# A change to a kernel

A Trainium2 kernel in raw Bass. Each change is traced through the code before it is run; then its result is given, and at the end why.

## The inputs

From the reference program:

~~~python
D_MODEL = 1024
BATCH = 1
SEQ = 1024
DEPTH = 1
CTX_LEN = 256
GRID_W = 64
D_MIX = D_MODEL
W_A = D_MIX // 4
W_B = D_MIX // 4
W_C = D_MIX // 4
W_D = D_MIX - W_A - W_B - W_C
MLSTM_HEADS = 4
MLSTM_HD = W_A // MLSTM_HEADS
MLSTM_CHUNK = 64
SGU_GROUPS = 4
SGU_GD = W_B // SGU_GROUPS
SGU_CHUNK = 128
CONV_WIDTH = 31
CONV_PAD = CONV_WIDTH // 2
S5_P = 16
S5_GROUPS = W_D // S5_P
S5_N = 64
D_FF = -(-8 * D_MODEL // (3 * 256)) * 256
ALPHA = (2 * DEPTH) ** 0.25
BETA = (8 * DEPTH) ** -0.25
LN_EPS = 1e-5
OFF_B = 4 * W_A + 4 * MLSTM_HEADS
OFF_C = OFF_B + 2 * W_B
OFF_D = OFF_C + 2 * W_C
P_IN = OFF_D + W_D
_first_inputs = first_inputs
_narrow_inputs = first_inputs
EPS = 1e-6
CONV_WIDTH_2 = 4
MIX_WIDTH = 2 * D_MODEL
ATT_HEAD_DIM = 64
ATT_WIDTH = MIX_WIDTH // 4
ATT_HEADS = ATT_WIDTH // ATT_HEAD_DIM
Q_BLOCK = 128
SSD_HEAD_DIM = 64
SSD_WIDTH = MIX_WIDTH // 2
SSD_HEADS = SSD_WIDTH // SSD_HEAD_DIM
SSD_GROUPS = 2
SSD_STATE = 128
SSD_CHUNK = 128
DT_MIN = 0.001
def setup_inputs(seed=0):
    out = dict(first_inputs(seed))
    for name, value in second_inputs(seed + 1).items():
        if name != "x":
            out[name + "_2"] = value
    return out
def setup_inputs(seed=0):
    import zlib
    import numpy as np
    out = dict(_drawn_inputs(seed))
    spreads = {}
    factors = {'s5_glu_b': 8.0,
     'norm_g_2': 6.458,
     'q_norm_g_2': 8.0,
     'k_norm_g_2': 8.0,
     'forget_b_2': 8.0,
     'ssd_conv_b_2': 64.0,
     'ssd_dt_bias_2': 2.919,
     'ssd_d_2': 200.0,
     'ssd_norm_g_2': 47.361,
     'lru_conv_b_2': 8.0,
     'lru_w_a_2': 6.585,
     'lru_b_a_2': 200.0,
     'lru_w_x_2': 3.319,
     'lru_b_x_2': 64.0}
    for name, (base, spread) in spreads.items():
        noise = np.random.default_rng([zlib.crc32(name.encode()), seed]).standard_normal(out[name].shape)
        drawn = base * np.exp(spread * noise) if base else spread * noise
        out[name] = jnp.asarray(drawn.astype(out[name].dtype))
    for name, factor in factors.items():
        out[name] = (out[name] * factor).astype(out[name].dtype)
    return out
~~~

## The kernel

This version passes the check below. Parts that the changes do not touch are left out, as marked.

~~~python
import math
from contextlib import ExitStack, contextmanager
import concourse.bass as bass
from concourse import mybir
P = 128
F32 = mybir.dt.float32
ALU = mybir.AluOpType
ACT = mybir.ActivationFunctionType
AX = mybir.AxisListType.X
PSB = 512
D = 1024
KT = D // P
T = 1024
NT = T // P
HALF = 512
# ... lines 16 to 19 left out
O_Q, O_K, O_V, O_O, O_G = 0, W_MIX, 2 * W_MIX, 3 * W_MIX, 4 * W_MIX
O_B = O_G + 4 * HEADS
O_C = O_B + 2 * W_MIX
# ... lines 23 to 35 left out
ATT_W, ATT_H, ATT_HD = 512, 8, 64
SSD_W, SSD_H, SSD_P, SSD_G, SSD_N, SSD_C = 1024, 16, 64, 2, 128, 128
# ... lines 38 to 40 left out
Q_OFF, K_OFF, V_OFF, ZA_OFF = 0, ATT_W, 2 * ATT_W, 3 * ATT_W
# ... lines 42 to 49 left out
MT = MIX_W // P
# ... lines 51 to 60 left out
    def view(self, at, *shape, parts=P):
        n = math.prod(shape)
        assert at + n <= self.size, (at, shape)
        if at < X0:
            assert at + n <= X0
            v = self.t[0:parts, at:at + n]
        else:
            v = self.work[0:parts, at - X0:at - X0 + n]
        if len(shape) == 2:
            v = v.rearrange("p (a b) -> p a b", b=shape[1])
        elif len(shape) == 3:
            v = v.rearrange("p (a b c) -> p a b c", b=shape[1], c=shape[2])
        return v
# ... lines 74 to 87 left out
SIZE = 52800
# ... lines 89 to 117 left out
        free = sorted(nc.released_uncleared_semaphores)
# ... lines 119 to 127 left out
def semaphores(nc, S, ctx, prefix, names):
    n = len(names.split())
    if S.group is None:
        clear_if_used_up(nc, n)
    used_semaphores[0] += n
    return Named({n: ctx.enter_context(nc.semaphore(f"{prefix}_{n}")) for n in names.split()})
# ... lines 134 to 160 left out
def rounded(nc, S, name, at, *shape):
    return nc.alloc_sbuf_tensor_at(name, [P, *shape], FR, offset=S.base + 4 * at)
def psum(nc, ctx, name, *shape):
    return ctx.enter_context(nc.psum_tensor(name, [P, *shape], F32))
def col(S, name, i=0, n=1, parts=slice(0, P)):
    at, _ = COL[name]
# ... lines 167 to 171 left out
        self.nc, self.S, self.chunks, self.ring, self.rows = nc, S, list(range(first, last)), ring, rows
# ... lines 173 to 212 left out
        at, _ = COL["b_mod"]
# ... lines 214 to 220 left out
        A = S.arena
        xtok = A.view(Z0, NT, D)
        ctok = A.view(Z0 + NT * D, NTC, D)
        rows = A.view(Z0 + 10 * D, 3, P)
# ... lines 225 to 324 left out
        self.engine, self.sem, self.n = engine, sem, 0
# ... lines 326 to 341 left out
    A = S.arena
# ... lines 343 to 347 left out
    rows = A.view(C0, N * P)[0:8, :]
    first = A.view(WR0 + 500, 1)[0:8, :]
# ... lines 350 to 476 left out
def stage_mlstm(nc, I, S):
    A = S.arena
# ... lines 479 to 485 left out
    W = A.view(z, 4, 4 * P)
    z += 4 * 4 * P
    sums = A.view(z, NT, 8 * V1)
# ... lines 489 to 497 left out
    part = (slice(0, 64), slice(64, 128))
    order = [NT, NT + 1] + list(range(NT))
    with memory(S) as ctx:
# ... lines 501 to 504 left out
        with block_of(nc, S) as block:
# ... lines 506 to 616 left out
            def _(dve):
# ... lines 618 to 623 left out
                for n in range(NT - 1):
                    for d in range(2):
                        i, to = (n, n + 1) if d == 0 else (NT - 1 - n, NT - 2 - n)
# ... lines 627 to 667 left out
                to = S.htok.rearrange("p i (a e) d -> p i a e d", e=2)
# ... lines 669 to 671 left out
    A = S.arena
# ... lines 673 to 729 left out
    A = S.arena
# ... lines 731 to 737 left out
    V.pw = [A.view(z + i * DT * 9, 9, DT) for i in range(2)]
# ... lines 739 to 744 left out
    V.T = [A.view(SV0, S5G, P), A.view(X0 + V.N_CA, S5G, P)]
# ... lines 746 to 756 left out
def stage_front(nc, I, S):
    V = s5_views(S)
    A = S.arena
    DT, NS = 2 * KT, S5CC + S5C
    w = I["w_in"].rearrange("l (k p) n -> p (l k) n", p=P)
    tiles = [8, 9, 10, 11, 6, 7, 4, 5, 2, 3, 0, 1]
    first = [O_Q, O_Q + P, O_K, O_K + P, O_O, O_O + P, O_B, O_B + P] + [O_C + i * P for i in range(4)]
# ... lines 764 to 772 left out
        jobs.append((lambda k, tok=tok: S.hT[:, k, tok], lambda k: wt[:, k, 272:528], P, 256, "sv", i))
    for i in range(NT):
        tok = slice(i * P, (i + 1) * P)
        jobs.append((lambda k, tok=tok: S.hT[:, k, tok], lambda k: wt[:, k, 0:272], P, 272, "vg", i))
    for i in range(NTC):
        tok = slice(i * P, (i + 1) * P)
        jobs.append((lambda k, tok=tok: S.ctxT[:, k, tok], lambda k: wt[:, k, 0:272], P, 272, "vg", NT + i))
    for j in range(S5L):
        jobs.append((lambda k, j=j: S.hT[:, k, j::S5L], lambda k: wd[:, k, :], P, 256, "s5", j))
    for j in range(S5L):
        jobs.append((lambda k, j=j: S.ctxT[:, k, j::S5L], lambda k: wd[:, k, :], S5CC, 256, "s5c", j))
    for i in range(NTC):
        tok = slice(i * P, (i + 1) * P)
        jobs.append((lambda k, tok=tok: S.ctxT[:, k, tok], lambda k: wk[:, k, :], P, W_MIX, "kc", i))
# ... lines 787 to 789 left out
    at = SV0
    br = [A.view(at + i * 128, KT, S5P) for i in range(2)]
    crow = [A.view(at + 256 + i * P, P) for i in range(2)]
# ... lines 793 to 802 left out
    G, GD = 4, 64
# ... lines 804 to 812 left out
    with memory(S) as ctx:
# ... lines 814 to 822 left out
        cut = [slice(0, HALF), slice(HALF, T)]
        gated_bank = lambda q: pt[:, :] if q == 2 else pa[:, q % 3, :]
        with block_of(nc, S) as block:
# ... lines 826 to 862 left out
            def _(pe):
# ... lines 864 to 873 left out
                def job(n):
                    sta, mov, rows, cols, kind, _ = jobs[n]
# ... lines 876 to 886 left out
                def impulses():
                    pe.wait_ge(p.ca, 1)
                    for d in range(2):
                        for b in range(4):
# ... lines 891 to 893 left out
                            for i in range(4):
                                gr = 8 * (b // 2) + 2 * i + b % 2
                                part, t = slice(64 * (gr % 2), 64 * (gr % 2) + 64), d * KT + gr // 2
# ... lines 897 to 1048 left out
            def _(dve):
                step = Chain(dve, p.dve)
                def rate_powers():
# ... lines 1052 to 1072 left out
                    pw = lambda a, b: tuple(v[:, a:b, :] for v in V.pw)
# ... lines 1074 to 1249 left out
def stage_s5(nc, I, S):
    V = s5_views(S)
    A = S.arena
# ... lines 1253 to 1262 left out
    rows = [A.view(H0 + 6 * T + i * HALF, HALF)[0:2, :] for i in range(2)]
# ... lines 1264 to 1266 left out
    with memory(S) as ctx:
# ... lines 1268 to 1270 left out
        pv = psum(nc, ctx, "s6_v", 2, PSB)
        po = psum(nc, ctx, "s6_o", 2, PSB)
        pm = psum(nc, ctx, "s6_m", PSB)
        pt = psum(nc, ctx, "s6_t", PSB)
        with block_of(nc, S) as block:
# ... lines 1276 to 1290 left out
            def _(pe):
# ... lines 1292 to 1327 left out
                for b in range(4):
                    if b >= 2:
                        pe.wait_ge(s.gelu, b - 1)
                    for i in range(4):
                        g = 8 * (b // 2) + 2 * i + b % 2
                        o = po[:, b % 2, i * P:(i + 1) * P]
                        part = slice(64 * (g % 2), 64 * (g % 2) + 64)
                        pe.matmul(o, V.UT[:, g, S5CC:NS], K[:, g, :], start=True, stop=False)
                        for d in range(2):
                            t = d * KT + g // 2
                            first = S5P if d == 0 else 0
# ... lines 1339 to 1419 left out
    A = S.arena
# ... lines 1421 to 1463 left out
def stage_back(nc, I, S):
    here = lambda name, at, *shape: nc.alloc_sbuf_tensor_at(name, [P, *shape], F32, offset=S.base + 4 * at)
    h_part = S.first_half
    at = X0 + TILE8
# ... lines 1468 to 1480 left out
    gate = here("gate", at + 4 * HALF, 2, HALF)
# ... lines 1482 to 1489 left out
    cut = [slice(0, HALF), slice(HALF, T)]
# ... lines 1491 to 1508 left out
    with ExitStack() as ctx:
# ... lines 1510 to 1514 left out
        po, pn = others[:, 0:2, :], others[:, 2:4, :]
        next_part = SsdProjection(nc, I, S, ctx, pi, others, [w_raw[:, i].rearrange("p k c -> p (k c)") for i in range(2)],
                                  s.lo, s.used, s.hid_lo, sent)
        with nc.Block() as block:
# ... lines 1519 to 1619 left out
            def _(act):
# ... lines 1621 to 1696 left out
                for half in range(2):
                    base = first_of(half)
# ... lines 1699 to 1744 left out
            def _(dve):
# ... lines 1746 to 1853 left out
                for half in range(2):
                    base = first_of(half)
# ... lines 1856 to 1936 left out
FX0 = FD0 + 256
# ... lines 1938 to 1941 left out
        self.part = rounded(nc, S, f"{name}_part", at + 2 * cap, slots, 2, cap)
# ... lines 1943 to 1953 left out
    A = S.arena
# ... lines 1955 to 1959 left out
class SsdProjection:
    QN, N_SC, N, CAP = 256, 12, 20, 1088
    def __init__(self, nc, I, S, ctx, ps, pt, raw, raw_taken, slot_taken, small_free, stored):
        self.nc, self.I, self.S, self.ps, self.pt, self.raw = nc, I, S, ps, pt, raw
        self.raw_taken, self.slot_taken, self.small_free, self.stored = raw_taken, slot_taken, small_free, stored
        A = S.arena
# ... lines 1966 to 1983 left out
    def part(self, n):
# ... lines 1985 to 2029 left out
    def tile(self, pe, n, h):
        s, S, u = self.s, self.S, self.unit(n, h)
# ... lines 2032 to 2034 left out
        part = [self.part_of(n, a, KT, P) for a in range(2)]
# ... lines 2036 to 2043 left out
        s, S, ps, pt = self.s, self.S, self.ps, self.pt
# ... lines 2045 to 2138 left out
        nc, S, s, V = self.nc, self.S, self.s, self.V
        taps = lambda m, k: col(S, "ssd_conv_w_2", 12 * k + m)
        step = Chain(dve, s.dve)
# ... lines 2142 to 2176 left out
def stage_lru(nc, I, S):
    A = S.arena
    w = I["w_in_2"].rearrange("l (k p) n -> p (l k) n", p=P)
    xc, r, g, m2 = (A.view(Z0 + i * 4 * T, 4, T) for i in range(4))
    W = Pieces(nc, S, "lj", Z0 + 16 * T, 4, T)
# ... lines 2182 to 2188 left out
    with memory(S) as ctx:
# ... lines 2190 to 2194 left out
        with block_of(nc, S) as block:
# ... lines 2196 to 2212 left out
            def _(pe):
                def tile(n):
                    pe.wait_ge(s.lo, n + 1)
                    part = [W.part_of(n, a, KT, P) for a in range(2)]
# ... lines 2217 to 2228 left out
                for n in range(16):
                    gate, m, h = n // 8, (n // 2) % 4, n % 2
# ... lines 2231 to 2239 left out
            def _(act):
# ... lines 2241 to 2268 left out
                for n in range(16):
                    gate, m, h = n // 8, (n // 2) % 4, n % 2
                    act.wait_ge(s.mm, n + 1)
                    nc.scalar.activation((r, g)[gate][:, m, h * HALF:(h + 1) * HALF], pg[:, n % 4, :], ACT.Sigmoid,
                                         bias=col(S, ("lru_b_a_2", "lru_b_x_2")[gate], m)).then_inc(s.gates, 1)
# ... lines 2274 to 2290 left out
            def _(dve):
# ... lines 2292 to 2304 left out
                dve.wait_ge(s.exped, 2)
# ... lines 2306 to 2309 left out
                for n in range(4):
                    lo(n + 2)
                    dve.wait_ge(s.free, 2 * n + 2)
# ... lines 2313 to 2338 left out
                for m in range(4):
                    dve.wait_ge(s.free, 10 + 2 * m)
                    nc.vector.tensor_tensor(m2[:, m, :], m2[:, m, :], z[m], ALU.mult).then_inc(s.mixed, 1)
def stage_project_att(nc, I, S):
    A = S.arena
# ... lines 2344 to 2346 left out
    W = Pieces(nc, S, "aj", VB0 + 6 * T, 4, 4 * FW)
    qk = A.view(QK0, 8, T)
    za = A.view(ZA0, 4, T)
# ... lines 2350 to 2356 left out
    one = A.view(C0 + T, T)[0:ATT_H, :]
    halves = [1, 0]
    first = [m * P for m in range(8)] + [ZA_OFF + m * P for m in range(4)]
# ... lines 2360 to 2364 left out
    with memory(S) as ctx:
        s = semaphores(nc, S, ctx, "aj", "r0 r1 hi lo done free bias act exped dve logs rows one squared mean eps root")
        ps = psum(nc, ctx, "aj_ps", 4, PSB)
        pm = psum(nc, ctx, "aj_m", 2, PSB)
        pr = psum(nc, ctx, "aj_r", 2, PSB)
        raw = (s.r0, s.r1)
        with block_of(nc, S) as block:
            @block.sync
            def _(sp):
                for n in range(N):
                    if n >= 2:
                        sp.wait_ge(s.lo, n - 1)
                    if n < 4:
# ... lines 2378 to 2381 left out
                        if n < 2:
                            sp.dma_start(dst[:, :, VN:], w[:, rows, F_OFF:F_OFF + ATT_H]).then_inc(raw[n % 2], 16)
# ... lines 2384 to 2386 left out
                    if n == 1:
                        sp.dma_start(fb, I["forget_b_2"].broadcast_to([P, ATT_H])).then_inc(s.bias, 16)
            @block.tensor
            def _(pe):
# ... lines 2391 to 2397 left out
                for x in range(2):
                    n = 2 * x
                    pe.wait_ge(s.lo, n + 2)
                    for i in range(NT):
                        u = NT * x + i
                        if u >= 4:
                            pe.wait_ge(s.free, u - 3)
# ... lines 2405 to 2410 left out
                for n in range(4, N):
                    m = n - 4
                    pe.wait_ge(s.lo, n + 1)
                    part = [W.part_of(n, a, KT, P) for a in range(2)]
                    for h in range(2):
                        u = U0 + 2 * m + h
                        pe.wait_ge(s.free, u - 3)
# ... lines 2418 to 2430 left out
            def _(act):
# ... lines 2432 to 2441 left out
                for x in range(2):
                    for i in range(NT):
# ... lines 2444 to 2448 left out
                        nc.scalar.activation(v[:, i, 2 * c:2 * c + 2, 0:3:2, :],
                                             ps[:, u % 4, 0:VN].rearrange("p (a e d) -> p a e d", e=2, d=ATT_HD),
                                             ACT.Copy).then_inc(s.free, 1)
                    if x == 0:
# ... lines 2453 to 2455 left out
                        nc.scalar.activation(e, e, ACT.Exp).then_inc(s.exped, 1)
                        act.wait_ge(s.exped, 1)
                        nc.scalar.activation(ln, e, ACT.Ln, bias=1.0).then_inc(s.exped, 1)
                for m in range(12):
                    if m + 6 < N:
                        hi(m + 6)
                    for h in range(2):
                        u = U0 + 2 * m + h
                        act.wait_ge(s.done, u + 1)
                        if m < 8:
                            nc.scalar.activation(qk[:, m, h * HALF:(h + 1) * HALF], ps[:, u % 4, :], ACT.Copy)\
                                .then_inc(s.free, 1)
                        else:
                            nc.scalar.activation(za[:, m - 8, h * HALF:(h + 1) * HALF], ps[:, u % 4, :], ACT.Silu)\
                                .then_inc(s.free, 1)
                    if m < 8:
                        act.wait_ge(s.free, U0 + 2 * m + 2)
                        if m:
                            act.wait_ge(s.mean, m)
                        nc.scalar.activation(sq, qk[:, m, :], ACT.Square).then_inc(s.squared, 1)
# ... lines 2476 to 2478 left out
            def _(dve):
# ... lines 2480 to 2488 left out
                dve.wait_ge(s.free, NT)
                dve.wait_ge(s.bias, 16)
                step(nc.vector.tensor_tensor(f, f, fb.unsqueeze(1).broadcast_to([P, NT, ATT_H]), ALU.add))
                step(nc.vector.tensor_scalar(ww, f, -1.0, None, ALU.mult))
                nc.vector.tensor_tensor(e, ww, f, ALU.min).then_inc(s.act, 1)
                dve.wait_ge(s.exped, 2)
                log1p_tail(step, nc, e, ln, ww, ww)
                step(nc.vector.tensor_scalar(f, f, 0.0, None, ALU.min))
                nc.vector.tensor_tensor(ww, ww, f, ALU.subtract).then_inc(s.logs, 1)
                step(nc.vector.memset(one, 1.0))
                step(nc.vector.tensor_scalar(gq, col(S, "q_norm_g_2"), ATT_HD ** -0.5, None, ALU.mult))
                def divide(m):
                    dve.wait_ge(s.mean, m + 1)
                    nc.vector.tensor_scalar(rs[:, m % 2, :], pm[:, :, :].rearrange("p a b -> p (a b)"), EPS, None, ALU.add)\
                        .then_inc(s.eps, 1)
                    dve.wait_ge(s.root, m + 1)
                    step(nc.vector.reciprocal(rs[:, m % 2, :], rs[:, m % 2, :]))
                    g = gq if m < 4 else col(S, "k_norm_g_2")
                    step(nc.vector.scalar_tensor_tensor(out=qk[:, m, :], in0=qk[:, m, :], scalar=g, in1=rs[:, m % 2, :],
                                                        op0=ALU.mult, op1=ALU.mult))
                for m in range(12):
                    if m + 6 < N:
                        lo(m + 6)
                    if m == 2:
                        dve.wait_ge(s.rows, 1)
                        nc.vector.tensor_tensor_scan(S.crow, one, pr[0:ATT_H, :, :].rearrange("p a b -> p (a b)"), 0.0,
                                                     ALU.mult, ALU.add)
                    if 1 <= m <= 8:
                        divide(m - 1)
def stage_attention(nc, I, S):
    A = S.arena
    NP, G = ATT_H // 2, 4
    qk = A.view(QK0, 8, T)
# ... lines 2522 to 2544 stand in the diff
        p, g = halves[n]
        return [(p, i, c) for i in range(G * g, G * g + G) for c in range(g + 1)]
# ... lines 2547 to 2759 stand in the diff
                            if n >= 2:
                                dve.wait_ge(s.turned, n - 1)
                            xs = X[:, G * (n % 2):G * (n % 2) + G, :].rearrange("p i (e r) -> p i e r", e=2)
                            nc.vector.tensor_copy(xs[:, :, :, 0], hi32[:, n % 2, :, :])
                            nc.vector.tensor_tensor(xs[:, :, :, 1], nm[:, n % 2, :, :], hi32[:, n % 2, :, :],
# ... lines 2765 to 2780 stand in the diff
    zs = A.view(ZS0, NT, SSD_W)
    xt = A.view(XT0, NT, SSD_W)
    bt = A.view(BT0, NT, SSD_G * SSD_N)
    xc = A.view(XC0, 12, T)
    V = ssd_small(S)
    dt, adt, ea, ds, et, dsk = V.dt, V.adt, V.ea, V.ds, V.et, V.dsk
    at = XC0
    R = A.view(at, SSD_H, P)
# ... lines 2789 to 2796 left out
    mix = A.view(ZS0, NT, SSD_W)
    with memory(S) as ctx:
        s = semaphores(nc, S, ctx, "ss", "dve sent R G gm seg E M xdt xds Y off st_mm st upd y_ok sq ms root"
                                      " gated turned out n")
        pa = psum(nc, ctx, "ss_a", 4, PSB)
        pd = psum(nc, ctx, "ss_d", 2, PSB)
        po = psum(nc, ctx, "ss_o", 2, PSB)
        with block_of(nc, S) as block:
            @block.sync
            def _(sp):
                for c in range(NC):
                    sp.wait_ge(s.out, c + 1)
                    sp.dma_start(S.kept_mix[0][:, c * SSD_W:(c + 1) * SSD_W], mix[:, c, :]).then_inc(s.sent, 16)
# ... lines 2810 to 2846 left out
            def _(pe):
                def turn(c):
# ... lines 2849 to 2853 left out
                for c in range(NC):
# ... lines 2855 to 2860 left out
                    mm.then_inc(s.G, 1)
# ... lines 2862 to 2889 left out
            def _(dve):
# ... lines 2891 to 2900 left out
                for c in range(NC):
                    dve.wait_ge(s.G, c + 1)
# ... lines 2903 to 2942 left out
def stage_out(nc, I, S):
    A = S.arena
# ... lines 2945 to 2947 left out
    W = Pieces(nc, S, "fo", Z0 + 16 * T, 2, 2 * T)
# ... lines 2949 to 2960 left out
    order = list(range(4, 12)) + list(range(4)) + list(range(12, 16))
    with memory(S) as ctx:
        s = semaphores(nc, S, ctx, "fo", "r0 r1 hi lo lru mhi mlo done x0 x1 sum turned copied o0 o1")
# ... lines 2964 to 2966 left out
        with block_of(nc, S) as block:
# ... lines 2968 to 2990 left out
            def _(pe):
                def turn(n):
# ... lines 2993 to 2999 left out
                for n in range(KT):
                    pe.wait_ge(s.lo, n + 1)
                    part = [W.part_of(n, a, MT, P) for a in range(2)]
# ... lines 3003 to 3017 left out
            def _(act):
# ... lines 3019 to 3031 left out
                for n, q in enumerate(slots):
# ... lines 3033 to 3036 left out
                    nc.scalar.activation(HI[q // 4][:, q % 4, :], A.view(H0 + q * T, T), ACT.Copy).then_inc(s.mhi, 1)
# ... lines 3038 to 3044 left out
            def _(dve):
# ... lines 3046 to 3056 left out
                for n in range(KT):
# ... lines 3058 to 3060 left out
                    for h in range(2):
                        u = 2 * n + h
                        cut = slice(h * HALF, (h + 1) * HALF)
# ... lines 3064 to 3067 left out
def mixer_views(S):
    A = S.arena
    S.xT = A.view(X0, KT, T)
    S.ctxT = A.view(C0, KT, TC)
    S.z = A.view(Z0, Z_TILES, T)
    S.kct = A.view(KC0, NTC, W_MIX)
    S.vt = A.view(VT0, (NT + NTC) * HEADS, HD + 1)
    S.gates = A.view(GT0, NT + NTC, 16)
    S.sv = A.view(SV0, NT, W_MIX)
    S.u5 = A.view(U50, S5G, S5L, S5P)
    S.u5c = A.view(U5C0, S5G, S5L, S5P)
    S.htok = A.view(Z0 + 10 * T, NT * HEADS, HD).rearrange("p (i h) d -> p i h d", h=HEADS)
    S.crow = A.view(C0, T)[0:ATT_H, :]
def build(nc, I, out, upto=99, dumps=()):
    used_semaphores[0] = 0
    with ExitStack() as ctx:
        S = Views()
        S.group = None
        S.base = -(-nc.sbuf_base // 32) * 32
        arena = ctx.enter_context(nc.sbuf_tensor("arena", [P, X0], F32))
        A = S.arena = Arena(arena, SIZE)
        S.ident, S.ones, S.mean, S.t_le, S.t_ge, S.t_lt, S.t_gt, S.blk = (
            A.view(m, P) for m in (M_IDENT, M_ONES, M_MEAN, M_TLE, M_TGE, M_TLT, M_TGT, M_BLK))
        S.cols = A.view(M_COLS, N_COLS)
        S.mod = A.view(M_MOD, 48, 2)
        S.cs = A.view(M_CS, KT, 2)
        S.sc1 = A.view(M_SC1, KT, 2)
        S.sc2 = A.view(M_SC2, KT)
        S.x_w, S.x_b, S.h_w, S.h_b = (A.view(M_WX + 8 * i, KT) for i in range(4))
        S.hT = A.view(H0, KT, T)
        S.yT = S.hT
        S.a = A.view(M_SMALL, NT + NTC, 8)
        S.expn = A.view(M_SMALL + 80, NT, 8)
        S.u = A.view(M_SMALL + 144, NT + NTC, 8)
        S.w_in = A.view(M_SMALL + 224, NT, 8).rearrange("p i (e a d) -> p i e a d", e=2, a=2)
        S.floor = A.view(M_SMALL + 288, NT, 8).rearrange("p i (e a d) -> p i e a d", e=2, a=2)
        S.decay = A.view(M_SMALL + 352, NT, 4)
        S.M = [A.view(H0 + d * T, T)[0:8, :] for d in range(2)]
# ... lines 3106 to 3111 stand in the diff
        S.h2 = lambda part, k, at, n: S.first_half[:, part, k, at:at + n] if at < HALF else \
            S.second_half[:, k, part * HALF + at - HALF:part * HALF + at - HALF + n]
        n = 0
        for number, phase in enumerate(PHASES):
            with ExitStack() as memory_of_phase:
                A.work = memory_of_phase.enter_context(nc.sbuf_tensor(f"work_{number}", [P, SIZE - X0], F32))
                mixer_views(S)
                for stage in phase:
                    if n < upto:
                        stage(nc, I, S)
                    n += 1
                for i, (d, at, k) in enumerate(dumps):
# ... lines 3124 to 3132 left out
def kernel(**inputs):
# ... lines 3134 to 3138 left out
    for name, a in inputs.items():
        a = _np.ascontiguousarray(a)
        arrays[f"in_{name}"] = a
        args[name] = nc.dram_tensor(f"in_{name}", a.shape, F32, kind="ExternalInput").ap()
    out = nc.dram_tensor("out_0", _OUT, F32, kind="ExternalOutput").ap()
    build(nc, args, out)
    return _run(nc, [arrays], core_ids=[0]).results[0]["out_0"]
~~~

## The check

Each version is built for the chip and then run in the instruction-level simulator with its race detector on. The run must end, and the outputs must be finite and agree with the reference within bounds. A version can fail by a data race, a semaphore race, a deadlock, NaN or inf, wrong values, a read of memory that it has not written, or a refusal by the build. The simulator fills memory that was never written with NaN and refuses most reads of bytes that still belong to an earlier tile.

## Change 1, to the kernel above

~~~diff
--- before.py
+++ after.py
@@ -2522,23 +2522,29 @@
     v = A.view(VB0, NT * NP, VW).rearrange("p (i a) w -> p i a w", i=NT)
     za = A.view(ZA0, 4, T)
     mix = A.view(MA0, 4, T)
-    cb = A.view(FX0, 4, T)
-    cd = A.view(FX0 + 4 * T, 4, T)
+    qk_r = [rounded(nc, S, f"at_qk{m}", FX0 + m * T, T) for m in range(8)]
     PT = A.view(FX0 + 8 * T, 6, HALF)
-    assert FX0 + 11 * T <= SIZE
+    c_r = rounded(nc, S, "at_c", FX0 + 11 * T, T)
+    sm = A.view(FX0 + 12 * T, 2, HALF)
+    assert FX0 + 13 * T <= SIZE
     X = A.view(ML0, 2 * G, P)
     num = A.view(ML0 + T, 2, HALF)
     inv = A.view(ML0 + 2 * T, 2, HALF)
     MR = rounded(nc, S, "at_MR", ML0 + 3 * T, 2, HALF)
     at = C0 + T
     ones_r = rounded(nc, S, "at_ones", at, P)
-    hi = rounded(nc, S, "at_hi", at + 128, 2, G, 2)
+    ident_r = rounded(nc, S, "at_ident", at + 128, P)
+    late_r = rounded(nc, S, "at_late", at + 256, P)
+    early_r = rounded(nc, S, "at_early", at + 384, P)
+    pick_r = rounded(nc, S, "at_pick", at + 512, ATT_H)
+    hi = rounded(nc, S, "at_hi", at + 528, 2, G, 2)
     hi32 = hi[:, :, :, :].bitcast(F32)
-    no = A.view(at + 160, P)
-    ct = A.view(at + 288, NT, ATT_H)
-    mx = A.view(at + 352, 2 * G * 2, 3).rearrange("p (x i e) n -> p x i e n", x=2, e=2)
-    nm = A.view(at + 400, 2 * G, 2).rearrange("p (x i) e -> p x i e", x=2)
+    ct = A.view(at + 560, NT, ATT_H)
+    mx = A.view(at + 624, 2 * G * 2, 2).rearrange("p (x i e) n -> p x i e n", x=2, e=2)
+    nm = A.view(at + 656, 2 * G, 2).rearrange("p (x i) e -> p x i e", x=2)
+    r16 = A.view(at + 688, 2, 64)[0:16]
     part = (slice(0, 64), slice(64, 128))
+    rows = (slice(0, 40), slice(64, 104))
     halves = [(p, g) for p in range(NP) for g in range(2)]
     H = len(halves)
     def scores_of(n):
@@ -2547,213 +2553,228 @@
     def weights_of(n):
         p, g = halves[n]
         return [(p, g, j) for j in range(G * g + G)]
-    order = []
-    for n in range(H + 1):
-        first = []
-        if n < H:
-            if n % 2 == 0:
-                first += [("row", (halves[n][0], e)) for e in range(2)]
-            first += [("max", u) for u in scores_of(n)]
-        second = [("soft", u) for u in weights_of(n - 1)] if n else []
-        late = 2 if second else 0
-        a = b = 0
-        while a < len(first) or b < len(second):
-            if a < len(first) and (b >= len(second) - late or a * max(1, len(second) - late) <= b * len(first)):
-                order.append((n, *first[a]))
-                a += 1
-            else:
-                if a == len(first) and n < H and (a, b) != (0, 0) and ("turn", n) not in [(o[1], o[2]) for o in order]:
-                    order.append((n, "turn", n))
-                order.append((n - 1, *second[b]))
-                b += 1
-        if n < H and ("turn", n) not in [(o[1], o[2]) for o in order]:
-            order.append((n, "turn", n))
-    max_units = [u for n in range(H) for u in scores_of(n)]
+    order = [(0, "max", u) for u in scores_of(0)] + [(0, "turn", None)] + [(1, "max", u) for u in scores_of(1)]
+    for n in range(H):
+        ahead = scores_of(n + 2) if n + 2 < H else []
+        for b, u in enumerate(weights_of(n)):
+            order.append((n, "soft", u))
+            if b == 1 and n + 1 < H:
+                order.append((n + 1, "turn", None))
+            if ahead:
+                order.append((n + 2, "max", ahead[b]))
+    max_units = [(n, *u) for n, kind, u in order if kind == "max"]
     soft_units = [u for n in range(H) for u in weights_of(n)]
     nth_max = {u: k for k, u in enumerate(max_units)}
     nth_soft = {u: k for k, u in enumerate(soft_units)}
-    last_max = [nth_max[scores_of(n)[-1]] for n in range(H)]
     last_soft = [nth_soft[weights_of(n)[-1]] for n in range(H)]
     def key_width(i, c):
         return min(HALF, (i + 1) * P - c * HALF)
-    def key_parts(i, c):
-        w = key_width(i, c)
-        return (w, False) if (c + 1) * HALF <= i * P else (w - P, True)
+    def ends(i, c):
+        return (c + 1) * HALF > i * P
     def query_columns(g, j):
         return max(0, (j - G * g) * P)
     with memory(S) as ctx:
-        s = semaphores(nc, S, ctx, "at", "set ct ctc rows rowsc masked scores logits m hi x turned mr soft diag exped pv"
-                                         " num inv out back")
-        pr = psum(nc, ctx, "at_s", 2, PSB)
-        pw = psum(nc, ctx, "at_w", 4, PSB)
+        s = semaphores(nc, S, ctx, "at", "set ct ctc q_d q_a consts scores logits m hi x turned mr soft exped pv num sums to"
+                                         " fro0 fro1 rec away bcast zaed inv out back")
+        fro = (s.fro0, s.fro1)
+        pr = psum(nc, ctx, "at_s", 3, PSB)
+        pw = psum(nc, ctx, "at_w", 3, PSB)
         po = psum(nc, ctx, "at_o", 2, PSB)
+        banks, freed = {}, []
+        for n, kind, u in order:
+            if kind == "max":
+                k = nth_max[(n, *u)]
+                for e in range(2):
+                    banks[(n, u, e)] = len(freed)
+                    freed.append((s.logits, 2 * k + e + 1))
+            elif kind == "turn":
+                banks[(n, "turn")] = len(freed)
+                freed.append((s.mr, n + 1))
         with block_of(nc, S) as block:
             @block.sync
             def _(sp):
                 sp.dma_start(A.view(H0, TILE8), S.kept_mix[0]).then_inc(s.back, 16)
+                for n in range(H - 1):
+                    sp.wait_ge(s.sums, 2 * n + 2)
+                    for e in range(2):
+                        sp.dma_start(S.sums[0][n, e:e + 1, :], sm[64 - 64 * e:65 - 64 * e, n % 2, :]).then_inc(s.to, 16)
+                    sp.wait_ge(s.to, 32 * n + 32)
+                    if n >= 2:
+                        sp.wait_ge(s.away, 16 * n - 16)
+                    sp.dma_start(r16[:, n % 2, :], S.sums[0][n].rearrange("e (q s) -> (e q) s", s=64))\
+                        .then_inc(fro[n % 2], 16)
                 sp.wait_ge(s.back, 16)
             @block.tensor
             def _(pe):
                 for i in range(NT):
                     t = pe.transpose(po[:, 0, 8 * i:8 * i + 8], S.crow[:, i * P:(i + 1) * P], S.ident[0:8, 0:8])
                 t.then_inc(s.ct, 1)
+                def free(x):
+                    if x >= 3:
+                        pe.wait_ge(*freed[x - 3])
                 def values(k):
                     p, g, j = soft_units[k]
                     a = query_columns(g, j)
                     pe.wait_ge(s.exped, 2 * k + 2)
                     if j == 0 and p + g:
-                        pe.wait_ge(s.num, 4 * (2 * p + g))
+                        pe.wait_ge(s.num, 2 * (2 * p + g))
+                        pe.wait_ge(s.sums, 2 * (2 * p + g))
                     if k == 0:
                         pe.wait_ge(s.ctc, 1)
                     for e in range(2):
                         mm = pe.matmul(po[:, e, a:HALF], v[:, j, p, 64 * e:64 * e + 128], PT[:, 2 * (k % 3) + e, a:HALF],
                                        start=(j == 0), stop=(j == G * g + G - 1))
                     mm.then_inc(s.pv, 1)
+                pe.wait_ge(s.consts, 2)
+                pe.wait_ge(s.set, 1)
                 for n, kind, u in order:
-                    if kind == "row":
-                        p, e = u
-                        if p or e:
-                            pe.wait_ge(s.rowsc, 2 * p + e)
-                        if p and not e:
-                            pe.wait_ge(s.mr, 2 * p)
-                        for c in range(2):
-                            mm = pe.matmul(pr[:, c, :], S.ident[0:ATT_H, 2 * p + e:2 * p + e + 1].broadcast_to([ATT_H, P]),
-                                           S.crow[:, c * HALF:(c + 1) * HALF], start=True, stop=True)
-                        mm.then_inc(s.rows, 1)
-                    elif kind == "max":
+                    if kind == "max":
                         p, i, c = u
-                        k = nth_max[u]
                         w = key_width(i, c)
-                        pe.wait_ge(s.rowsc, 2 * p + 2)
-                        if k:
-                            pe.wait_ge(s.logits, k)
-                        if n and i % G == 0 and c == 0:
-                            pe.wait_ge(s.mr, n)
+                        if p < 2:
+                            pe.wait_ge(s.q_d, p + 1)
+                        pe.wait_ge(s.q_a, p + 1 if p < 2 else 2 * p)
+                        x = [banks[(n, u, e)] % 3 for e in range(2)]
                         for e in range(2):
-                            mm = pe.matmul(pr[:, e, 0:w], qk[part[e], p, i * P:(i + 1) * P],
-                                           qk[part[e], 4 + p, c * HALF:c * HALF + w], start=True, stop=True)
-                        mm.then_inc(s.scores, 1)
+                            free(banks[(n, u, e)])
+                            pe.matmul(pr[:, x[e], 0:w], qk_r[p][part[e], i * P:(i + 1) * P],
+                                      qk_r[4 + p][part[e], c * HALF:c * HALF + w], start=True, stop=False)
+                        for e in range(2):
+                            mm = pe.matmul(pr[:, x[e], 0:w], pick_r[rows[e], 2 * p + e:2 * p + e + 1].broadcast_to([40, P]),
+                                           c_r[rows[e], c * HALF:c * HALF + w], start=False, stop=not ends(i, c))
+                            if ends(i, c):
+                                mm = pe.matmul(pr[:, x[e], w - P:w], ident_r[:, :], late_r[:, :], start=False, stop=True)
+                            mm.then_inc(s.scores, 1)
                     elif kind == "turn":
                         pe.wait_ge(s.x, n + 1)
+                        free(banks[(n, "turn")])
                         for i in range(G):
-                            t = pe.transpose(pr[:, 0, i * P:(i + 1) * P], X[:, G * (n % 2) + i, :], S.ident)
+                            t = pe.transpose(pr[:, banks[(n, "turn")] % 3, i * P:(i + 1) * P], X[:, G * (n % 2) + i, :], S.ident)
                         t.then_inc(s.turned, 1)
                     else:
                         p, g, j = u
                         k = nth_soft[u]
                         a = query_columns(g, j)
-                        if k >= 2:
-                            pe.wait_ge(s.exped, 2 * k - 2)
+                        diagonal = j >= G * g
                         if j == 0:
                             pe.wait_ge(s.mr, n + 1)
-                        if k == 0:
-                            pe.wait_ge(s.set, 1)
+                        y = [(2 * k + e) % 3 for e in range(2)]
                         for e in range(2):
-                            pe.matmul(pw[:, 2 * (k % 2) + e, a:HALF], ones_r[part[e], :], MR[part[e], n % 2, a:HALF],
+                            if 2 * k + e >= 3:
+                                pe.wait_ge(s.exped, 2 * k + e - 2)
+                            pe.matmul(pw[:, y[e], a:HALF], ones_r[part[e], :], MR[part[e], n % 2, a:HALF],
                                       start=True, stop=False)
                         for e in range(2):
-                            mm = pe.matmul(pw[:, 2 * (k % 2) + e, a:HALF], qk[part[e], 4 + p, j * P:(j + 1) * P],
-                                           qk[part[e], p, g * HALF + a:(g + 1) * HALF], start=False, stop=True)
-                        mm.then_inc(s.soft, 1)
+                            mm = pe.matmul(pw[:, y[e], a:HALF], qk[part[e], 4 + p, j * P:(j + 1) * P],
+                                           qk[part[e], p, g * HALF + a:(g + 1) * HALF], start=False, stop=not diagonal)
+                            if not diagonal:
+                                mm.then_inc(s.soft, 1)
+                        if diagonal:
+                            for e in range(2):
+                                pe.matmul(pw[:, y[e], a:a + P], ident_r[:, :], early_r[:, :], start=False, stop=True)\
+                                    .then_inc(s.soft, 1)
                         if k:
                             values(k - 1)
                 values(len(soft_units) - 1)
             @block.scalar
             def _(act):
+                nc.scalar.activation(qk_r[4][:, :], qk[:, 4, :], ACT.Copy).then_inc(s.q_a, 1)
                 act.wait_ge(s.ct, 1)
                 nc.scalar.activation(ct, po[:, 0, 0:64].rearrange("p (i h) -> p i h", h=ATT_H), ACT.Copy)\
                     .then_inc(s.ctc, 1)
                 act.wait_ge(s.ctc, 1)
+                nc.scalar.activation(qk_r[5][:, :], qk[:, 5, :], ACT.Copy).then_inc(s.q_a, 1)
                 def numerators(n):
-                    p, g = halves[n]
                     act.wait_ge(s.pv, last_soft[n] + 1)
                     if n >= 2:
                         act.wait_ge(s.out, n - 1)
                     for e in range(2):
                         nc.scalar.activation(num[part[e], n % 2, :], po[part[e], e, :], ACT.Copy).then_inc(s.num, 1)
-                        nc.scalar.activation(inv[part[e], n % 2, :], po[part[1 - e], e, :], ACT.Copy).then_inc(s.num, 1)
                 for n, kind, u in order:
-                    if kind == "row":
-                        p, e = u
-                        act.wait_ge(s.rows, 2 * p + e + 1)
-                        if p >= 2:
-                            act.wait_ge(s.logits, last_max[2 * p - 3] + 1)
-                        nc.scalar.activation(cb[:, 2 * (p % 2) + e, :], pr[:, :, :].rearrange("p a b -> p (a b)"),
-                                             ACT.Copy).then_inc(s.rowsc, 1)
-                    elif kind == "turn":
+                    if kind == "turn":
                         act.wait_ge(s.turned, n + 1)
                         if n >= 2:
-                            act.wait_ge(s.soft, last_soft[n - 2] + 1)
-                        nc.scalar.activation(MR[:, n % 2, :], pr[:, 0, :], ACT.Copy).then_inc(s.mr, 1)
+                            act.wait_ge(s.soft, 2 * last_soft[n - 2] + 2)
+                        nc.scalar.activation(MR[:, n % 2, :], pr[:, banks[(n, "turn")] % 3, :], ACT.Copy).then_inc(s.mr, 1)
                     elif kind == "soft":
                         p, g, j = u
                         k = nth_soft[u]
                         a = query_columns(g, j)
-                        act.wait_ge(s.soft, k + 1)
-                        if j >= G * g:
-                            act.wait_ge(s.diag, G * n + j - G * g + 1)
                         if k >= 3:
                             act.wait_ge(s.pv, k - 2)
                         for e in range(2):
-                            nc.scalar.activation(PT[:, 2 * (k % 3) + e, a:HALF], pw[:, 2 * (k % 2) + e, a:HALF],
+                            act.wait_ge(s.soft, 2 * k + e + 1)
+                            nc.scalar.activation(PT[:, 2 * (k % 3) + e, a:HALF], pw[:, (2 * k + e) % 3, a:HALF],
                                                  ACT.Exp, bias=ct[:, j, 2 * p + e:2 * p + e + 1]).then_inc(s.exped, 1)
                         if j == 0 and n:
                             numerators(n - 1)
+                        if j == 1 and g == 1 and p < NP - 2:
+                            nc.scalar.activation(qk_r[p + 2][:, :], qk[:, p + 2, :], ACT.Copy).then_inc(s.q_a, 1)
+                        if j == 3 and g == 1 and p < NP - 2:
+                            nc.scalar.activation(qk_r[6 + p][:, :], qk[:, 6 + p, :], ACT.Copy).then_inc(s.q_a, 1)
                 numerators(H - 1)
+                for e in range(2):
+                    nc.scalar.activation(inv[part[e], (H - 1) % 2, :], po[part[1 - e], e, :], ACT.Copy).then_inc(s.num, 1)
             @block.gpsimd
             def _(pool):
                 pool.memset(ones_r[:, :].bitcast(F32), 1.0).then_inc(s.set, 1)
-                def gate(n):
-                    p, g = halves[n]
+                for n, (p, g) in enumerate(halves):
                     cut = slice(g * HALF, (g + 1) * HALF)
-                    pool.wait_ge(s.inv, 2 * n + 2)
-                    pool.tensor_tensor(mix[:, p, cut], num[:, n % 2, :], za[:, p, cut], ALU.mult).then_inc(s.out, 1)
-                for n, kind, u in order:
-                    if kind == "row":
-                        p, e = u
-                        pool.wait_ge(s.rowsc, 2 * p + e + 1)
-                        if p >= 2:
-                            pool.wait_ge(s.logits, last_max[2 * p - 3] + 1)
-                        pool.affine_select(out=cd[:, 2 * (p % 2) + e, :].rearrange("p (i s) -> p i s", s=P),
-                                           in_=cb[:, 2 * (p % 2) + e, :].rearrange("p (i s) -> p i s", s=P),
-                                           compare_op=ALU.is_ge, fill=-1e30, base=0, pattern=[[0, NT], [-1, P]],
-                                           channel_multiplier=1).then_inc(s.masked, 1)
-                    elif kind == "turn" and n >= 2:
-                        gate(n - 2)
-                gate(H - 2)
-                gate(H - 1)
+                    pool.wait_ge(s.num, 2 * n + 2)
+                    pool.tensor_tensor(num[:, n % 2, :], num[:, n % 2, :], za[:, p, cut], ALU.mult).then_inc(s.zaed, 1)
+                    if n < H - 1:
+                        pool.wait_ge(s.rec, n + 1)
+                        pool.dma_start(S.sums[1][n].rearrange("e (q s) -> (e q) s", s=64), r16[:, n % 2, :])\
+                            .then_inc(s.away, 16)
+                        pool.wait_ge(s.away, 16 * n + 16)
+                        if n >= 2:
+                            pool.wait_ge(s.out, n - 1)
+                        for e in range(2):
+                            pool.dma_start(inv[part[e], n % 2, :], S.sums[1][n, e:e + 1, :].broadcast_to([64, HALF]))\
+                                .then_inc(s.bcast, 16)
+                        pool.wait_ge(s.bcast, 32 * n + 32)
+                        pool.wait_ge(s.zaed, n + 1)
+                        pool.tensor_tensor(mix[:, p, cut], num[:, n % 2, :], inv[:, n % 2, :], ALU.mult).then_inc(s.out, 1)
             @block.vector
             def _(dve):
                 step = Chain(dve, s.hi)
-                step(nc.vector.tensor_scalar(no, S.t_le, -1.0, 1e30, ALU.add, ALU.mult))
+                nc.vector.tensor_copy(qk_r[0][:, :], qk[:, 0, :]).then_inc(s.q_d, 1)
+                step(nc.vector.memset(c_r[:, :].bitcast(F32), 0.0))
+                for e in range(2):
+                    nc.vector.tensor_copy(c_r[64 * e:64 * e + 8, :], S.crow)
+                nc.vector.tensor_copy(ident_r[:, :], S.ident)
+                nc.vector.tensor_scalar(late_r[:, :], S.t_ge, -1.0, 1e30, ALU.add, ALU.mult)
+                nc.vector.tensor_scalar(early_r[:, :], S.t_le, -1.0, 1e30, ALU.add, ALU.mult)
+                for e in range(2):
+                    nc.vector.tensor_tensor(pick_r[rows[e], :], S.ident[rows[e], 64 * e:64 * e + 8],
+                                            S.ident[rows[e], 64 * e + 32:64 * e + 40], ALU.add)
                 step(nc.vector.memset(X, 0.0))
                 step(nc.vector.memset(mx, -3.0e38))
-                def divide(n):
-                    dve.wait_ge(s.num, 4 * n + 4)
-                    nc.vector.reciprocal(inv[:, n % 2, :], inv[:, n % 2, :]).then_inc(s.inv, 1)
-                    dve.wait_ge(s.inv, 2 * n + 1)
-                    nc.vector.tensor_tensor(num[:, n % 2, :], num[:, n % 2, :], inv[:, n % 2, :], ALU.mult)\
-                        .then_inc(s.inv, 1)
+                for e in range(2):
+                    nc.vector.tensor_tensor(c_r[64 * e + 32:64 * e + 40, :], S.crow, c_r[0:8, :].bitcast(F32),
+                                            ALU.subtract).then_inc(s.consts, 1)
+                nc.vector.tensor_copy(qk_r[1][:, :], qk[:, 1, :]).then_inc(s.q_d, 1)
+                def sums(n):
+                    dve.wait_ge(s.pv, last_soft[n] + 1)
+                    if n >= 2:
+                        dve.wait_ge(s.to, 32 * n - 32)
+                    for e in range(2):
+                        row = slice(64 - 64 * e, 65 - 64 * e)
+                        nc.vector.tensor_copy(sm[row, n % 2, :], po[row, e, :]).then_inc(s.sums, 1)
+                def reciprocals(n):
+                    dve.wait_ge(fro[n % 2], 16 * (n // 2 + 1))
+                    nc.vector.reciprocal(r16[:, n % 2, :], r16[:, n % 2, :]).then_inc(s.rec, 1)
                 for n, kind, u in order:
                     if kind == "max":
                         p, i, c = u
-                        k = nth_max[u]
-                        before, ends = key_parts(i, c)
-                        dve.wait_ge(s.scores, k + 1)
-                        dve.wait_ge(s.masked, 2 * p + 2)
+                        k = nth_max[(n, *u)]
+                        w = key_width(i, c)
                         for e in range(2):
-                            row = 2 * (p % 2) + e
-                            if before:
-                                r = nc.vector.tensor_tensor_reduce(
-                                    pr[:, e, 0:before], pr[:, e, 0:before], cb[:, row, c * HALF:c * HALF + before], 1.0,
-                                    -3.0e38, ALU.add, ALU.max, mx[:, n % 2, i % G, e, c:c + 1])
-                            if ends:
-                                r = nc.vector.tensor_tensor_reduce(
-                                    pr[:, e, before:before + P], pr[:, e, before:before + P], cd[:, row, i * P:(i + 1) * P], 1.0,
-                                    -3.0e38, ALU.add, ALU.max, mx[:, n % 2, i % G, e, 2:3])
-                        r.then_inc(s.logits, 1)
-                        if k == last_max[n]:
-                            dve.wait_ge(s.logits, k + 1)
+                            dve.wait_ge(s.scores, 2 * k + e + 1)
+                            nc.vector.tensor_reduce(mx[:, n % 2, i % G, e, c:c + 1], pr[:, banks[(n, u, e)] % 3, 0:w], AX,
+                                                    ALU.max).then_inc(s.logits, 1)
+                        if u == scores_of(n)[-1]:
+                            dve.wait_ge(s.logits, 2 * k + 2)
                             step(nc.vector.tensor_reduce(nm[:, n % 2, :, :], mx[:, n % 2, :, :, :], AX, ALU.max,
                                                          negate=True))
                             step(nc.vector.tensor_copy(hi[:, n % 2, :, :], nm[:, n % 2, :, :]))
@@ -2765,16 +2786,17 @@
                                                     ALU.subtract).then_inc(s.x, 1)
                     elif kind == "soft":
                         p, g, j = u
-                        k = nth_soft[u]
-                        if j >= G * g:
-                            a = query_columns(g, j)
-                            dve.wait_ge(s.soft, k + 1)
-                            b = pw[:, 2 * (k % 2):2 * (k % 2) + 2, a:a + P]
-                            nc.vector.tensor_tensor(b, b, no.unsqueeze(1).broadcast_to([P, 2, P]), ALU.add)\
-                                .then_inc(s.diag, 1)
+                        if j == 0 and n >= 2:
+                            reciprocals(n - 2)
                         if j == 1 and n:
-                            divide(n - 1)
-                divide(H - 1)
+                            sums(n - 1)
+                reciprocals(H - 2)
+                n, (p, g) = H - 1, halves[H - 1]
+                dve.wait_ge(s.num, 2 * H + 2)
+                nc.vector.reciprocal(inv[:, n % 2, :], inv[:, n % 2, :]).then_inc(s.inv, 1)
+                dve.wait_ge(s.inv, 1)
+                dve.wait_ge(s.zaed, H)
+                nc.vector.tensor_tensor(mix[:, p, g * HALF:(g + 1) * HALF], num[:, n % 2, :], inv[:, n % 2, :], ALU.mult)
 def stage_ssd(nc, I, S):
     A = S.arena
     NC, HG = T // SSD_C, SSD_H // SSD_G
@@ -3106,6 +3128,7 @@
         S.out = out
         S.kept = [nc.dram_tensor(f"kept_{i}", (P, TILE8), F32, kind="Internal").ap() for i in range(2)]
         S.spill = nc.dram_tensor("spilled", (P, 10752), F32, kind="Internal").ap()
+        S.sums = [nc.dram_tensor(f"sums_{i}", (2 * ATT_H, 2, HALF), F32, kind="Internal").ap() for i in range(2)]
         S.kept_mix = [nc.dram_tensor(f"kept_mix_{i}", (P, k * T), F32, kind="Internal").ap() for i, k in enumerate((8, 4))]
         S.first_half = rounded(nc, S, "h_part", X0, 2, KT, HALF)
         S.second_half = rounded(nc, S, "h2_part", H0, KT, T)
~~~

### Trace

1. Hunks in order.
   - Views: `cb`/`cd` give way to `qk_r` (8 rounded tiles at FX0..FX0+8T). New: `c_r` (11T), `sm` (12T), `ident_r`, `late_r`, `early_r`, `pick_r`, `r16`. `mx` shrinks to two columns and `rows` is added.
   - Schedule: `order`, `banks` and `freed` are rebuilt; `pr` and `pw` get 3 banks each.
   - Semaphores go from 21 to 28.
   - sync: a DRAM round trip of sums into `r16`.
   - tensor: row bias and masks become matmuls.
   - scalar: copies into `qk_r`, fewer `po` copies.
   - gpsimd: gating, DMAs to and from `S.sums[1]`.
   - vector: constants, plain reduces, `sums`, `reciprocals`, a special last half.
   - build: `S.sums`, two DRAM tensors of (16, 2, 512).

2. Small views. From `at`: ones 0–128, ident 128–256, late 256–384, early 384–512, pick 512–520, hi 528–544, ct 560–624, mx 624–656, nm 656–672, r16 688–816. Nothing overlaps, and project_att already views T words at C0+T. At FX0: `qk_r` 0–8T, `PT` 6·512 = 3T at 8T–11T, `c_r` 11T–12T, `sm` 12T–13T. Whether `FX0 + 13 * T <= SIZE` holds depends on constants left out, as does whatever else might sit there. PSUM is 3+3+2 = 8 banks, as the old 2+4+2.

3. Does the order pair up? Even n has 4 scores and 4 weights; odd n has 8 and 8. `ahead` is scores of n+2, the same parity, so `ahead[b]` always exists. The list begins max0 ×4, turn 0, max1 ×8, then soft(0,0), max(2), soft(0,1), turn 1, max(2), and so on. Turn n+1 precedes soft(n+1,0).

4. Banks of `pr`. Units 0–3 of n=0 take indices 0–7, turn 0 takes 8, n=1 starts at 9. Index 8 reuses bank 2, last held by index 5, freed at `(s.logits, 6)`; index 11 waits `(s.mr, 1)`. DVE increments logits once per e in the same max order, so each threshold names exactly the reduce of that bank. The two e's are on neighbouring indices, hence different banks, and the two row tiles do not share one.

5. Banks of `pw`: `(2 * k + e) % 3`, with a wait for exped 2k+e−2. For k=1, e=1 (index 3) that is exped 1, the exp of index 0. Middle k=10, e=0: index 20 waits 18, meaning index 17 is done. ACT waits `2 * k + e + 1` of soft, and soft is incremented once per e on either branch, by the last matmul into that bank. MR reuse waits `2 * last_soft[n - 2] + 2`, matching the doubled count.

6. Are masks right? The old `no` came from `S.t_le` for key-by-query tiles, so `t_le[p,c]` is 1 for p≤c; `early_r` is the same array. The old affine_select kept query ≥ key; `late_r` from `t_ge` is 0 there. `ends(4,0)`: 512>512 is false; `ends(4,1)` true with w=128, mask on 0:128. For g=0, i=3: w=512, mask on 384:512. These masks accumulate onto columns already written in the open group, so they add. An identity times −1e30 stays finite.

7. Row bias. `c_r` is zeroed, rows 64e..64e+8 hold rounded crow, rows 64e+32..64e+40 the remainder. `pick_r[rows[e]]` is 1 at r=h and r=32+h. All 40 contracted rows are written. Is `c_r[0:8]` finished before the remainder reads it? After its copy come several DVE operations and two `step` calls; Chain's body is left out, but as used elsewhere it waits for its instruction, and DVE is a strict FIFO. The two SBUF inputs of that subtract both start in quadrant 0, so the different-quadrant hang described in the Trainium skill's VectorE page does not arise. `pe.wait_ge(s.consts, 2)` follows the last constant.

8. `qk_r` writers. p=0: `q_d` 1 and `q_a` 1 (tile 4). p=1: 2 and 2. p=2 waits `q_a` 4: tiles 2 and 6 are copied at n=1, j=1 and j=3; its first max sits in the n=2 stretch. p=3 waits 6, tiles 3 and 7 at n=3; its first max is in n=4's stretch. No wait points forward.

9. Does ACT reading `po` collide with DVE's `sums`? ACT reads bank 0 partitions 0–63 and bank 1 partitions 64–127. DVE reads row 64 of bank 0 and row 0 of bank 1. These are the other quadrants; the Trainium skill's PSUM page says different quadrants of one bank may be accessed together. `v[:, j, p, 64*e:64*e+128]` puts the denominators at exactly those rows.

10. Overwriting `po`. The first `values` of half n waits num 2n and sums 2n. For n=7 both are 14; seven numerators and `sums(0..6)` supply them. PE issues it after the matmuls of soft(n,1); DVE reaches `sums(n-1)` at soft(n,1) after only max(n+2, 0), already issued by PE. No cycle.

11. The round trip. sync n=0: sums 2, two DMAs, `s.to` 32, then fro0. n=2: waits away 16, which is pool's n=0 read of slot 0. n=6: away 80, n=0..4. DVE `sums(n)` reuses `sm` after to 32n−32; sync itself waits for all of 32(n−1) before issuing more, so no partial mix of increments can satisfy it. fro is split by parity, and DMA n+2 follows away of n, which follows reciprocal n, which follows fro of n. Last: `reciprocals(6)` waits fro0 64, supplied by n=0,2,4,6.

12. gpsimd. Write to `S.sums[1]`, wait away 16n+16, broadcast back, wait bcast 32n+32, so only one generation is in flight. `inv` slot reuse waits out n−1, the multiply of n−2. Could `numerators(m)` deadlock on out m−1? It needs pool's m−2, needing `reciprocals(m-2)` at DVE's soft(m,0), while ACT is at soft(m+1,0). Everything lies earlier.

13. Last half. num reaches 16, then two inv copies make 18 = 2H+2. inv slot 1 was last read by pool's n=5; `numerators(7)` waited out 6. DVE then waits inv 1 and zaed 8; pool's n=7 gives the eighth. `mix` of half 7 is written by DVE only.

14. `mx`: odd n writes columns 0 and 1, even n only column 0, and slot n%2 follows g, so even slots keep −3e38 in column 1. Rounded scores affect only the stabilising maximum, which cancels because the exponent and its sums use the same MR.

15. Operand legality. Partition starts are 0, 32, 64 and 96, with 40 rows at 0 or 64; DVE uses at most one PSUM input; gpsimd touches SBUF and DRAM only. The zero-step stationary column is now of rounded type; the Trainium skill does not say anything against it.

16. Weighing: no fault was found. Open points are the unseen space above FX0+11T, the clearing of seven more semaphores, and the rounded broadcast stationary. The riskiest new access is DVE reading `po` beside ACT and before the next `values`; it closes by quadrant and by `pe.wait_ge(s.sums, 2 * (2 * p + g))`. The forecast is a pass.

Verdict before the run: it passes the check (chance of passing: 77 in 100).

### Result

The version passed the check. It also gave the right result on a Trainium2 chip.

## Why change 1 passed

A near version failed with a data race:

~~~text
PsumBankConflict: PSUM bank conflict (core 0): PE WRITE(at_s) and the earlier PE WRITE(at_s) both use PSUM bank 1, partitions 0-31, and nothing orders them: the earlier instruction is PE instruction #7978 and engine PE is only synchronized with PE instructions through #7968. PSUM collision: two Tensor Engine matmuls from different row tiles (stationary operands at SBUF partitions 64 and 0, tiling mode 64x128) write the same PSUM bank quadrant (partitions 0-127 and 0-127) without ordering. The PE array runs different row tiles of one tiling mode concurrently; on trn2 this is NRT error 1004 (PSUM_COLLISION) at 4 or more fp32 columns per matmul and silently wrong sums at 1-2 columns.
[cut]
~~~

From that version to this one (the hunks that bear on the fault; 5 others are left out):

~~~diff
--- before.py
+++ after.py
@@ -2545,4 +2545,5 @@
     r16 = A.view(at + 688, 2, 64)[0:16]
     part = (slice(0, 64), slice(64, 128))
+    rows = (slice(0, 40), slice(64, 104))
     halves = [(p, g) for p in range(NP) for g in range(2)]
     H = len(halves)
@@ -2638,6 +2641,6 @@
                                       qk_r[4 + p][part[e], c * HALF:c * HALF + w], start=True, stop=False)
                         for e in range(2):
-                            mm = pe.matmul(pr[:, x[e], 0:w], pick_r[0:40, 2 * p + e:2 * p + e + 1].broadcast_to([40, P]),
-                                           c_r[0:40, c * HALF:c * HALF + w], start=False, stop=not ends(i, c))
+                            mm = pe.matmul(pr[:, x[e], 0:w], pick_r[rows[e], 2 * p + e:2 * p + e + 1].broadcast_to([40, P]),
+                                           c_r[rows[e], c * HALF:c * HALF + w], start=False, stop=not ends(i, c))
                             if ends(i, c):
                                 mm = pe.matmul(pr[:, x[e], w - P:w], ident_r[:, :], late_r[:, :], start=False, stop=True)
@@ -2735,14 +2739,20 @@
             def _(dve):
                 step = Chain(dve, s.hi)
-                nc.vector.tensor_copy(qk_r[0][:, :], qk[:, 0, :]).then_inc(s.q_r, 1)
-                step(nc.vector.memset(c_r[0:40, :].bitcast(F32), 0.0))
-                nc.vector.tensor_copy(c_r[0:8, :], S.crow)
+                nc.vector.tensor_copy(qk_r[0][:, :], qk[:, 0, :]).then_inc(s.q_d, 1)
+                step(nc.vector.memset(c_r[:, :].bitcast(F32), 0.0))
+                for e in range(2):
+                    nc.vector.tensor_copy(c_r[64 * e:64 * e + 8, :], S.crow)
                 nc.vector.tensor_copy(ident_r[:, :], S.ident)
                 nc.vector.tensor_scalar(late_r[:, :], S.t_ge, -1.0, 1e30, ALU.add, ALU.mult)
                 nc.vector.tensor_scalar(early_r[:, :], S.t_le, -1.0, 1e30, ALU.add, ALU.mult)
-                nc.vector.tensor_tensor(pick_r[0:40, :], S.ident[0:40, 0:8], S.ident[0:40, 32:40], ALU.add)
+                for e in range(2):
+                    nc.vector.tensor_tensor(pick_r[rows[e], :], S.ident[rows[e], 64 * e:64 * e + 8],
+                                            S.ident[rows[e], 64 * e + 32:64 * e + 40], ALU.add)
                 step(nc.vector.memset(X, 0.0))
                 step(nc.vector.memset(mx, -3.0e38))
-                nc.vector.tensor_tensor(c_r[32:40, :], S.crow, c_r[0:8, :].bitcast(F32), ALU.subtract).then_inc(s.consts, 1)
+                for e in range(2):
+                    nc.vector.tensor_tensor(c_r[64 * e + 32:64 * e + 40, :], S.crow, c_r[0:8, :].bitcast(F32),
+                                            ALU.subtract).then_inc(s.consts, 1)
+                nc.vector.tensor_copy(qk_r[1][:, :], qk[:, 1, :]).then_inc(s.q_d, 1)
                 def sums(n):
                     dve.wait_ge(s.pv, last_soft[n] + 1)
~~~

The easiest place to break was a score bank, which takes several accumulating matmuls. For e=1 the score matmul uses `qk_r[p][part[e], ...]`, with stationary rows at partition 64. The row-bias matmul into the same `pr[:, x[e], 0:w]` uses `pick_r[rows[e], ...]` and `c_r[rows[e], ...]`, and `rows = (slice(0, 40), slice(64, 104))` starts it at 64 too. Both therefore sit in one row tile.

The near version took `pick_r[0:40, ...]` for both e. For e=1 that put a write from row tile 0 behind a write from row tile 64, in one bank, with no wait between. The message names bank 1, stationary operands at 64 and 0 and mode 64x128; the pair is likely the e=1 score and its bias.

The rule is in the message and on the skill's PSUM page: different row tiles of one tiling mode must not write one bank quadrant unordered. The new copies of `c_r` and `pick_r` at 64 supply the second tile's data, and `pe.wait_ge(s.consts, 2)` covers both remainders.

The mask matmuls contract all 128 rows, a different mode; the run raised nothing on them.

The trace in hindsight. The forecast was right. Steps 4, 7 and 15 came nearest to the deciding point. Step 4 separates the two e's by bank, step 7 shows that the 40 rows are written, and step 15 notes "40 rows at 0 or 64". None states that score and bias must share a row tile within one bank, so the real risk was closed only in part.

Step 10 is false in "after only max(n+2, 0)": from n=2 DVE also runs `reciprocals(n - 2)` at j=0, waiting on `fro`, and for n=6 and n=7 there is no max ahead. There is still no cycle, since `sums(n - 2)` came at soft(n-1, 1).

Step 2 left space to unseen constants and step 7 leaned on Chain's unseen body. The result settles space, semaphore clearing and the rounded broadcast stationary.

To carry over. When a small matmul of the same tiling mode is added to an open accumulation group whose other matmuls use half the array's rows, check that its operands start in the same row tile as the others of that mode that write that bank, or that a wait or an explicit drain orders them.
